# A change to a kernel

A Trainium2 kernel in raw Bass. Each change is traced through the code before it is run; then its result is given, and at the end why.

## The inputs

From the reference program:

~~~python
D_MODEL = 1024
BATCH = 1
SEQ = 1024
DEPTH = 2
HEAD_DIM = 64
N_HEADS = D_MODEL // HEAD_DIM
N_HEADS_A = N_HEADS // 2
N_HEADS_B = N_HEADS - N_HEADS_A
N_HEADS_C = N_HEADS
IDX_HEADS = 16
IDX_DIM = 64
TOPK_MAX = 256
DIL_PATTERNS = ((128, 1), (512, 4), (2048, 16))
Q_BLOCK = 128
D_FF = 2816
CONV_WIDTH = 3
P_DIM = 256
ROPE_THETA = 10000.0
EPS = 1e-6
N_EVEN = (DEPTH + 1) // 2
N_ODD = DEPTH // 2
EVEN_SPLITS = (N_HEADS_A * HEAD_DIM,) * 3 + (N_HEADS_A,) + (N_HEADS_B * HEAD_DIM,) * 3 + (IDX_HEADS * IDX_DIM, IDX_DIM, IDX_HEADS)
WIN_EVEN = int(sum(EVEN_SPLITS))
WIN_ODD = 3 * N_HEADS_C * HEAD_DIM
kernel_name = "fox_dsa_dilated_hybrid_trunk"
_drawn_inputs = setup_inputs
def setup_inputs(seed: int = 0) -> dict:
    key = jax.random.key(seed)
    ks = jax.random.split(key, 24)
    f32 = jnp.float32
    nrm = lambda k, shape, sc: jax.random.normal(k, shape, f32) * sc
    gain = lambda k, shape: 1.0 + 0.05 * jax.random.normal(k, shape, f32)
    return {
        "x": nrm(ks[0], (BATCH, SEQ, D_MODEL), 1.0),
        "p": nrm(ks[1], (DEPTH, BATCH, SEQ, P_DIM), 1.0),
        "norm_mix": gain(ks[2], (DEPTH, D_MODEL)),
        "w_in_even": nrm(ks[3], (N_EVEN, D_MODEL, WIN_EVEN), D_MODEL ** -0.5),
        "b_forget": 3.0 + 0.5 * jax.random.normal(ks[4], (N_EVEN, N_HEADS_A), f32),
        "q_norm_a": gain(ks[5], (N_EVEN, HEAD_DIM)),
        "k_norm_a": gain(ks[6], (N_EVEN, HEAD_DIM)),
        "q_norm_b": gain(ks[7], (N_EVEN, HEAD_DIM)),
        "k_norm_b": gain(ks[8], (N_EVEN, HEAD_DIM)),
        "w_in_odd": nrm(ks[9], (N_ODD, D_MODEL, WIN_ODD), D_MODEL ** -0.5),
        "q_norm_c": gain(ks[10], (N_ODD, HEAD_DIM)),
        "k_norm_c": gain(ks[11], (N_ODD, HEAD_DIM)),
        "w_out": nrm(ks[12], (DEPTH, D_MODEL, D_MODEL), 0.5 * D_MODEL ** -0.5),
        "norm_ffn": gain(ks[13], (DEPTH, D_MODEL)),
        "w_gate": nrm(ks[14], (DEPTH, D_MODEL, D_FF), D_MODEL ** -0.5),
        "w_up": nrm(ks[15], (DEPTH, D_MODEL, D_FF), D_MODEL ** -0.5),
        "conv_w": nrm(ks[16], (DEPTH, CONV_WIDTH, D_FF), CONV_WIDTH ** -0.5),
        "conv_b": nrm(ks[17], (DEPTH, D_FF), 0.02),
        "w_down": nrm(ks[18], (DEPTH, D_FF, D_MODEL), 0.5 * D_FF ** -0.5),
        "norm_ple": gain(ks[19], (DEPTH, D_MODEL)),
        "w_ple_gate": nrm(ks[20], (DEPTH, D_MODEL, D_MODEL), D_MODEL ** -0.5),
        "w_ple_proj": nrm(ks[21], (DEPTH, P_DIM, D_MODEL), 0.5 * P_DIM ** -0.5),
    }
def setup_inputs(seed=0):
    import zlib
    import numpy as np
    out = dict(_drawn_inputs(seed))
    spreads = {}
    factors = {'norm_mix': 4.154,
     'q_norm_a': 8.0,
     'k_norm_a': 8.0,
     'q_norm_b': 8.0,
     'k_norm_b': 8.0,
     'q_norm_c': 8.0,
     'k_norm_c': 8.0,
     'conv_b': 6.852,
     'norm_ple': 8.0}
    for name, (base, spread) in spreads.items():
        noise = np.random.default_rng([zlib.crc32(name.encode()), seed]).standard_normal(out[name].shape)
        drawn = base * np.exp(spread * noise) if base else spread * noise
        out[name] = __import__('jax').numpy.asarray(drawn.astype(out[name].dtype))
    for name, factor in factors.items():
        out[name] = (out[name] * factor).astype(out[name].dtype)
    return out
~~~

## The kernel

This version passes the check below. Parts that the changes do not touch are left out, as marked.

~~~python
from contextlib import ExitStack
import numpy as np
import concourse.bass as bass
from concourse import mybir
ALU = mybir.AluOpType
ACT = mybir.ActivationFunctionType
AX_X = mybir.AxisListType.X
F32 = mybir.dt.float32
F32R = mybir.dt.float32r
BF16 = mybir.dt.bfloat16
I32 = mybir.dt.int32
P = 128
D = 1024
SEQ = 1024
NT = SEQ // P
KD = D // P
HD = 64
FF = 2816
NFB = FF // P
PD = 256
IDXH = 16
TOPK = 256
TSEL = TOPK // P
EPS = 1e-6
NEG = -1e30
# ... lines 26 to 35 left out
    half = HD // 2
# ... lines 37 to 41 left out
    causal = np.where(dist >= 0, 0.0, NEG).astype(np.float32)
    mult = np.zeros(dist.shape)
# ... lines 44 to 46 left out
    fold = np.concatenate([np.tile(np.eye(HD), (2, 1)), np.zeros((P, HD))], 1)
    square = np.stack([np.eye(P), np.triu(np.ones((P, P))), np.ones((P, P)), fold]).astype(np.float32)
    bits = np.broadcast_to((1 << np.arange(30, -1, -1)).astype(np.int32), (P, 31))
    seen = (np.arange(P)[:, None] + P * np.arange(TSEL, NT)[None, :] + 1).astype(np.float32)
# ... lines 51 to 65 left out
    def sb(self, name, shape, dt=F32):
        return self.ctx.enter_context(self.nc.sbuf_tensor(f"{self.name}_{name}", shape, dt))
    def ps(self, name, shape, dt=F32):
        return self.ctx.enter_context(self.nc.psum_tensor(f"{self.name}_{name}", shape, dt))
    def sem(self, name):
        self.used.append(self.nc.alloc_semaphore(f"{self.name}_{name}"))
        return self.used[-1]
# ... lines 73 to 78 left out
def transpose_stage(nc, name, src, hi, lo, ident, kb, gain=None):
# ... lines 80 to 83 left out
    with Stage(nc, name) as st:
# ... lines 85 to 88 left out
        half = st.sb("half", [P, NT])
# ... lines 90 to 92 left out
        xn_ready, turned, hi_done, lo_done = (st.sem(n) for n in ("xn_ready", "turned", "hi_done", "lo_done"))
        block = st.block()
        def bank(t, h):
            return nbank * (t % 2) + h
        if gain is not None:
            @block.sync
            def _(sp):
# ... lines 100 to 102 left out
            def _(pool):
# ... lines 104 to 108 left out
        def _(act):
# ... lines 110 to 120 left out
        def _(dve):
# ... lines 122 to 135 left out
            for t in range(NT):
                if t + 1 < NT:
                    make(t + 1)
                for h in range(nbank):
                    dve.wait_ge(hi_done, nbank * t + h + 1)
                    dst = (slice(None), slice(h * nb, (h + 1) * nb), slice(t * P, (t + 1) * P))
# ... lines 142 to 144 left out
        def _(pe):
            for t in range(NT):
                pe.wait_ge(xn_ready, t + 1)
                for h in range(nbank):
                    if t >= 2:
                        pe.wait_ge(lo_done, nbank * (t - 2) + h + 1)
                    for k in range(nb):
                        col = (h * nb + k) * P
                        mm = pe.transpose(tp[:, bank(t, h), k * P:(k + 1) * P], xn[:, t % 2, col:col + P], ident)
                    mm.then_inc(turned, 1)
def dense_stage(nc, name, hi, lo, pieces, strip_w, chunks=2, store=None, resid=None, stats=None,
# ... lines 156 to 159 left out
    NB = 4
    stat_strips = len(rstd_strips)
    with Stage(nc, name) as st:
# ... lines 163 to 171 left out
        copied, squared, summed, rest_done = (st.sem(n) for n in ("copied", "squared", "summed", "rest_done"))
        stored = [st.sem(f"stored{b}") for b in range(2)]
        half = st.sb("half", [P, NT, strip_w // HD]) if stats is not None else None
# ... lines 175 to 184 left out
        def _(sp):
# ... lines 186 to 226 left out
        def _(act):
# ... lines 228 to 233 left out
            def body(s, b, w, w_next):
                if w_next:
                    split(s + 1, 1 - b, w_next)
                if store is not None:
                    for t in range(NT):
                        act.wait_ge(filled, NT * s + t + 1)
                        if not isinstance(s, int) or NT * s + t >= 2:
                            act.wait_ge(stored[t % 2], (s * (NT // 2) + (t // 2 + 1)) * 16)
                        if isinstance(s, int) and s in value_strips:
                            act.activation(vout[:, t % 2, :, 0, :], acc[:, t % NB, 0:w].rearrange("p (h d) -> p h d", d=HD),
                                           ACT.Copy).then_inc(copied, 1)
                            act.wait_ge(rest_done, NT * value_strips.index(s) + t + 1)
                            act.sem_inc(bank_free, 1)
                            continue
                        if stats is not None:
                            seen = NT * s + (t + 1) if not isinstance(s, int) else min(NT * s + t + 1, NT * stat_strips + 2)
                            act.wait_ge(squared, seen)
                        act.activation(out[:, t % 2, 0:w], acc[:, t % NB, 0:w], ACT.Copy).then_inc(copied, 1)
                        act.wait_ge(copied, NT * s + t + 1)
                        act.sem_inc(bank_free, 1)
            split(0, 0, widths[0])
            strips(act, body)
        @block.vector
        def _(dve):
            def split(s, b, w):
                for c in range(chunks):
                    dve.wait_ge(hi_ready, chunks * s + c + 1)
                    part = (slice(None), b, slice(c * kc, (c + 1) * kc), slice(0, w))
                    dve.tensor_tensor(w_lo[part], raw[:, c % 2, :, 0:w], w_hi[part].bitcast(F32), ALU.subtract).then_inc(lo_ready, 1)
            def body(s, b, w, w_next):
                if w_next:
                    split(s + 1, 1 - b, w_next)
                for t in range(NT):
                    if resid is not None:
                        dve.wait_ge(filled, NT * s + t + 1)
                        cols = resid[:, t, bass.ds(s * strip_w, w)]
                        dve.tensor_tensor(cols, acc[:, t % NB, 0:w], cols, ALU.add).then_inc(bank_free, 1)
                    if isinstance(s, int) and s in value_strips:
                        dve.wait_ge(copied, NT * s + t + 1)
                        dve.tensor_tensor(vout[:, t % 2, :, 1, :], acc[:, t % NB, 0:w].rearrange("p (h d) -> p h d", d=HD),
                                          vout[:, t % 2, :, 0, :].bitcast(F32), ALU.subtract).then_inc(rest_done, 1)
                    if stats is not None and (not isinstance(s, int) or s < stat_strips):
                        u = NT * s + t
                        dve.wait_ge(copied, u + 1)
                        dve.wait_ge(summed, u + 1)
                        dve.tensor_tensor(sq[:, 0:w], out[:, t % 2, 0:w], out[:, t % 2, 0:w], ALU.mult).then_inc(squared, 1)
                        dve.wait_ge(squared, u + 3)
                        g = w // HD
                        dve.tensor_reduce(stats[:, t, bass.ds(s * (strip_w // HD), g)],
                                          sq[:, 0:g * HD].rearrange("p (g d) -> p g d", d=HD), AX_X, ALU.add).then_inc(summed, 1)
            if stats is not None:
                dve.sem_inc(squared, 2)
                dve.sem_inc(summed, 1)
            split(0, 0, widths[0])
            strips(dve, body)
        if stats is not None:
            @block.gpsimd
            def _(pool):
                g = strip_w // HD
                pool.memset(half[:], -0.5).then_inc(rstd_step, 1)
                for n, s in enumerate(rstd_strips):
                    part = stats[:, :, s * g:(s + 1) * g]
                    pool.wait_ge(summed, NT * (s + 1) + 1)
                    pool.tensor_scalar(part, part, 1.0 / HD, EPS, ALU.mult, ALU.add).then_inc(rstd_step, 1)
# ... lines 298 to 301 left out
        def _(pe):
            def body(s, b, w, w_next):
                for t in range(NT):
                    pe.wait_ge(bank_free, NT * s + t + 1)
                    for k in range(KD):
                        if t == 0 and k % kc == 0:
                            pe.wait_ge(lo_ready, chunks * s + k // kc + 1)
                        mm = mm3(pe, acc[:, t % NB, 0:w], hi[:, k, t * P:(t + 1) * P], lo[:, k, t * P:(t + 1) * P],
                                 w_hi[:, b, k, 0:w], w_lo[:, b, k, 0:w], k == 0, k == KD - 1)
                    mm.then_inc(filled, 1)
                pe.wait_ge(filled, NT * (s + 1))
                pe.sem_inc(strip_done, 1)
            pe.sem_inc(bank_free, NB)
# ... lines 315 to 326 stand in the diff
        xn = st.sb("xn", [P, 2, NT, HD])
        stage = st.sb("stage", [P, 2, 2, NT, 2, HD])
        gains = st.sb("gains", [P, 2, HD])
        q2 = st.sb("q2", [P, 2, SEQ], F32R)
        kh = st.sb("kh", [P, 2, SEQ], F32R)
        kl = st.sb("kl", [P, 2, SEQ], F32R)
        if FOX:
            col = st.sb("col", [P, 2, NT])
            crow = st.sb("crow", [P, 2, SEQ])
            unit = st.sb("unit", [P, P], F32R)
            bar = st.sb("bar", [P, P], F32R)
        else:
            ra = st.sb("ra", [P, 2, NT, HD])
            rb = st.sb("rb", [P, 2, NT, HD])
            cs = st.sb("cs", [P, 2, NT, HD])
# ... lines 342 to 366 stand in the diff
            body(0, 0, True, False)
            with engine.Fori(0, LOOP) as j:
# ... lines 369 to 378 stand in the diff
                sp.dma_start(gains[:, i, :], g.partition_broadcast(P)).then_inc(tab_in, 16)
            if not FOX:
                for i in range(2):
                    sp.dma_start(cs[:, i, :, :], rope[i].rearrange("(t p) c -> p t c", p=P)).then_inc(tab_in, 16)
            def load(h, b):
                for i, at in enumerate((q_at, k_at)):
                    sp.dma_start(raw[:, b, i, :, :],
                                 proj[:, bass.ds(h * HD + at, HD)].rearrange("(t p) c -> p t c", p=P)).then_inc(raw_in[b], 16)
            def load_v(h, b):
                sp.dma_start(v[:, b, :, :].bitcast(F32),
                             vsplit[:, bass.ds(h * (2 * HD) + v_at, 2 * HD)].rearrange("(t p) c -> p t c", p=P)).then_inc(v_in[b], 16)
# ... lines 390 to 395 stand in the diff
                    load(2 * j + b + 2, b)
                    sp.wait_ge(pv_done, j * 24 + 12 * (b + 1))
                    load_v(2 * j + b + 2, b)
            for b in range(2):
                sp.wait_ge(v_in[b], 16 * (nh // 2))
        @block.gpsimd
        def _(pool):
            half = HD // 2
            pool.wait_ge(tab_in, 32 if FOX else 64)
            base = 0
            if not FOX:
                bc = lambda i, a, b: gains[:, i:i + 1, a:b].to_broadcast([P, NT, b - a])
                for i in range(2):
                    pool.tensor_tensor(cos_g[:, i, :, :], cs[:, 0, :, :], bc(i, 0, HD), ALU.mult).then_inc(pool_step, 1)
                    pool.tensor_tensor(sin_g[:, i, :, 0:half], cs[:, 1, :, 0:half], bc(i, half, HD), ALU.mult).then_inc(pool_step, 1)
                    pool.tensor_tensor(sin_g[:, i, :, half:HD], cs[:, 1, :, half:HD], bc(i, 0, half), ALU.mult).then_inc(pool_step, 1)
# ... lines 412 to 418 stand in the diff
                    pool.tensor_tensor(xn[:, i, :, :], raw[:, b, i, :, :],
# ... lines 420 to 427 stand in the diff
                                           gains[:, i:i + 1, :].unsqueeze(1).to_broadcast([P, NT, 2, HD]), ALU.mult).then_inc(pool_step, 1)
                    pool.tensor_copy(col[:, b, :], decay[:, :, bass.ds(h, 1)].rearrange("p t o -> p (t o)")).then_inc(pool_step, 1)
                    pool.wait_ge(pool_step, at + 5)
                else:
                    flat = lambda x: x[:, :, :, :].rearrange("p i t d -> p (i t) d")
                    pool.tensor_tensor(flat(ra), flat(xn), flat(cos_g), ALU.mult).then_inc(pool_step, 1)
                    pool.tensor_tensor(flat(rb)[:, :, 0:half], flat(xn)[:, :, half:HD], flat(sin_g)[:, :, 0:half], ALU.mult).then_inc(pool_step, 1)
                    pool.tensor_tensor(flat(rb)[:, :, half:HD], flat(xn)[:, :, 0:half], flat(sin_g)[:, :, half:HD], ALU.mult).then_inc(pool_step, 1)
                    pool.wait_ge(pool_step, at + 5)
                    twice = lambda x: flat(x).unsqueeze(2).to_broadcast([P, 2 * NT, 2, HD])
                    pool.tensor_tensor(stage[:, b, :, :, :, :].rearrange("p i t c d -> p (i t) c d"), twice(ra), twice(rb), ALU.add).then_inc(pool_step, 1)
# ... lines 439 to 592 stand in the diff
                    q = q2[:, b, t * P:(t + 1) * P]
                    barred = FOX and end == (t + 1) * P
                    pe.matmul(s, q, kl[:, b, at:end], start=True, stop=False)
                    mm = pe.matmul(s, q, kh[:, b, at:end], start=False, stop=not barred)
# ... lines 597 to 690 stand in the diff
        f = st.sb("f", [P, NT, nh])
        bias = st.sb("bias", [P, 1, nh])
        a = st.sb("a", [P, NT, nh])
        lf = st.sb("lf", [P, NT, nh])
        ps = st.ps("ps", [P, NT, nh])
        loaded, vstep, astep, sums = (st.sem(n) for n in ("loaded", "vstep", "astep", "sums"))
        block = st.block()
        @block.sync
        def _(sp):
            with nc.allow_non_contiguous_dma(reason="8 columns"):
                sp.dma_start(f[:], proj[:, F_AT:F_AT + nh].rearrange("(t p) c -> p t c", p=P)).then_inc(loaded, 16)
            sp.dma_start(bias[:, 0, :], b_forget.partition_broadcast(P)).then_inc(loaded, 16)
            sp.wait_ge(loaded, 32)
        @block.vector
        def _(dve):
# ... lines 706 to 711 left out
            link(dve.tensor_tensor(f[:], f[:], bias[:].to_broadcast([P, NT, nh]), ALU.add))
            dve.wait_ge(astep, 3)
            link(dve.scalar_tensor_tensor(lf[:], f[:], 0.0, a[:], ALU.min, ALU.subtract))
            dve.wait_ge(sums, 1)
            link(dve.tensor_scalar(decay[:], ps[:], -1.0 / SCALE, None, ALU.mult))
        @block.scalar
        def _(act):
# ... lines 719 to 725 left out
        def _(pe):
            pe.wait_ge(vstep, 2)
            for t in range(NT):
                for s in range(t):
                    pe.matmul(ps[:, t, :], square[:, 2, :], lf[:, s, :], start=(s == 0), stop=False)
                mm = pe.matmul(ps[:, t, :], square[:, 1, :], lf[:, t, :], start=(t == 0), stop=True)
            mm.then_inc(sums, 1)
def sel_at(t):
    return sum((s + 1) * P for s in range(TSEL, t))
SELW = sel_at(NT)
NSEL = NT - TSEL
def indexer_stage(nc, name, proj, rope, score, ident):
    T0 = TSEL
    QW = NSEL * P
    with Stage(nc, name) as st:
# ... lines 741 to 746 left out
        stage = st.sb("stage", [P, 2, NT, HD])
        q2 = st.sb("q2", [P, 2, QW], F32R)
        kh = st.sb("kh", [P, SEQ], F32R)
        kl = st.sb("kl", [P, SEQ], F32R)
        r = st.sb("r", [P, 2, SEQ])
        ps_s = st.ps("s", [P, 2, SEQ])
        ps_t = st.ps("t", [P, 2, 512])
        tab_in = st.sem("tab_in")
        raw_in = [st.sem(f"raw_in{b}") for b in range(2)]
        (dup_in, pool_step, raw_free, stage_ready, stage_free, turned, hi_done, lo_done, s_done, relu_done, acc_done, zeroed, s_free) = (
            st.sem(n) for n in ("dup_in", "pool_step", "raw_free", "stage_ready", "stage_free", "turned", "hi_done",
                                "lo_done", "s_done", "relu_done", "acc_done", "zeroed", "s_free"))
        seen = st.sem("seen")
# ... lines 760 to 769 left out
        def _(sp):
# ... lines 771 to 788 left out
        def _(pool):
# ... lines 790 to 812 left out
        def _(act):
# ... lines 814 to 817 left out
            def body(h, b, more):
                for t in range(T0, NT):
                    u = h * NSEL + (t - T0)
                    act.wait_ge(s_done, u + 1)
                    act.wait_ge(acc_done, u + 1)
                    act.activation(r[:, t % 2, 0:(t + 1) * P], ps_s[:, t % 2, 0:(t + 1) * P], ACT.Relu).then_inc(relu_done, 1)
                    if t - T0 < 2 and more:
                        hi_part(h + 1, 1 - b, t - T0)
# ... lines 826 to 832 left out
        def _(dve):
# ... lines 834 to 838 left out
            def body(h, b, more):
                for t in range(T0, NT):
                    u = h * NSEL + (t - T0)
                    cols = score[:, sel_at(t):sel_at(t + 1)]
                    dve.wait_ge(relu_done, u + 1)
                    dve.sem_inc(s_free, 1)
                    dve.scalar_tensor_tensor(cols, r[:, t % 2, 0:(t + 1) * P], wi[:, t, bass.ds(h, 1)], cols,
                                             ALU.mult, ALU.add).then_inc(acc_done, 1)
                    if t - T0 < 2 and more:
                        lo_part(h + 1, 1 - b, t - T0)
# ... lines 849 to 860 left out
        def _(pe):
            def turn(h, b, n):
                lo_t, hi_t = halves[n]
                if n == 0:
                    pe.wait_ge(stage_ready, h + 2)
                pe.wait_ge(lo_done, h * 2 + (1 + n))
                pe.sem_inc(seen, 1)
                for k in range(lo_t, hi_t):
                    mm = pe.transpose(ps_t[0:HD, n, (k - lo_t) * P:(k - lo_t + 1) * P], stage[:, b, k, :], ident)
                mm.then_inc(turned, 1)
                if n == 1:
                    pe.wait_ge(turned, h * 2 + 4)
                    pe.sem_inc(stage_free, 1)
            def body(h, b, more):
                pe.wait_ge(lo_done, h * 2 + 4)
                for t in range(T0, NT):
                    u = h * NSEL + (t - T0)
                    pe.wait_ge(s_free, u + 1)
                    for at in range(0, (t + 1) * P, 512):
                        end = min(at + 512, (t + 1) * P)
                        q = q2[:, b, (t - T0) * P:(t - T0 + 1) * P]
                        pe.matmul(ps_s[:, t % 2, at:end], q, kl[:, at:end], start=True, stop=False)
                        mm = pe.matmul(ps_s[:, t % 2, at:end], q, kh[:, at:end], start=False, stop=True)
                    mm.then_inc(s_done, 1)
                    if t - T0 < 2 and more:
                        turn(h + 1, 1 - b, t - T0)
            pe.sem_inc(s_free, 2)
            pe.wait_ge(stage_ready, 1)
            for n in range(2):
                for k in range(4):
                    mm = pe.transpose(ps_t[0:HD, n, k * P:(k + 1) * P], stage[:, 1, n * 4 + k, :], ident)
# ... lines 892 to 1043 left out
            def body(grp, last):
                for b in range(2):
                    for half in range(2):
                        unit(grp, b, half)
                    if not last:
                        act.wait_ge(gu_done, grp * 4 + (2 * b + 2))
                        split_gu(grp + 1, b)
                if not last:
                    act.wait_ge(group_done, grp + 2)
                    split_down(grp + 1)
# ... lines 1054 to 1081 left out
            def body(grp, last):
                for b in range(2):
                    for half in range(2):
                        unit(grp, b, half)
                    if not last and b == 0:
                        for n in range(2):
                            low(grp + 1, n)
                for t in range(NT):
                    for n in range(2):
                        dve.wait_ge(down_done, grp * 16 + (2 * t + n + 1))
                        cols = x[:, t, n * 512:(n + 1) * 512]
                        dve.tensor_tensor(cols, ps_d[:, (2 * t + n) % 4, :], cols, ALU.add).then_inc(added, 1)
                if not last:
                    for k in range(2, 6):
                        low(grp + 1, k)
# ... lines 1097 to 1230 left out
        ident = square[:, 0, :]
        fold = square[:, 3, 0:HD]
# ... lines 1233 to 1257 left out
                    merged = ms.sb("merged", [P, NT, D])
# ... lines 1259 to 1264 left out
                                decay = fs.sb("decay", [P, NT, 8])
# ... lines 1266 to 1276 left out
                                seen = ss.sb("seen", [P, NSEL])
# ... lines 1278 to 1306 left out
                p_hi = hs.sb("p_hi", [P, PD // P, SEQ], F32R)
                p_lo = hs.sb("p_lo", [P, PD // P, SEQ], F32R)
# ... lines 1309 to 1333 left out
~~~

## The check

Each version is built for the chip and then run in the instruction-level simulator with its race detector on. The run must end, and the outputs must be finite and agree with the reference within bounds. A version can fail by a data race, a semaphore race, a deadlock, NaN or inf, wrong values, a read of memory that it has not written, or a refusal by the build. The simulator fills memory that was never written with NaN and refuses most reads of bytes that still belong to an earlier tile. The race detector takes semaphore waits and drains, with what follows from them, as order. Queue order serves between TensorE's matmuls and transposes, except in the row-tile case below; on another engine it does not order a compute instruction's write after an earlier compute instruction's read, whatever the distance. It also counts as data races, when nothing orders them, two engines on one PSUM bank and 32-partition quadrant, reads included; two matmuls from different row tiles of one tiling mode into one bank and quadrant; and two Pool instructions in which different Q7 cores both read or both write the same 16 partitions, the cores being counted from each operand's start partition. A wait on an engine's compute instruction covers its earlier compute instructions. Most reads of SBUF or PSUM bytes last written under another tensor's name are refused, padding included.

## Change 1, to the kernel above

~~~diff
--- before.py
+++ after.py
@@ -315,12 +315,27 @@
             pe.sem_inc(strip_done, 1)
             strips(pe, body)
 def attention_stage(nc, name, proj, vsplit, q_at, k_at, v_at, nh, rope, q_gain, k_gain, rstd, q_grp, k_grp,
-                    masks, decay, merged, m_at, ident, fold, causal):
+                    masks, decay, merged, m_at, ident, fold, causal, mask_load=None):
     FOX = decay is not None
-    TURNS = 3 if FOX else 2
     ROWS = ((3, 2, 1, 0), (7, 6, 5, 4))
     KEYS = (4, 8)
     AT = [{t: sum(s + 1 for s in rows[:i]) * P for i, t in enumerate(rows)} for rows in ROWS]
+    turn0, turn1 = ([("k", 0), ("c", 0)], [("k", 1), ("c", 1)]) if FOX else ([("k", 0)], [("k", 1)])
+    ITEMS = ([("p", 0, 0), ("p", 0, 1), ("p", 0, 2), ("q", 0), ("p", 0, 3), ("f", 1)] + turn0
+             + [("p", 1, 0), ("p", 1, 1), ("p", 1, 2), ("q", 1), ("p", 1, 3), ("f", 0)] + turn1
+             + [("p", 1, 4), ("p", 1, 5), ("p", 1, 6), ("p", 1, 7)])
+    FIRST = [it for it in ITEMS if it[0] in "qkc"]
+    ROUNDED = [it for it in ITEMS if it[0] != "f"]
+    DRAINED = [it for it in ITEMS if it[0] != "c"]
+    N, N0, R, M, M0 = len(ITEMS), len(FIRST), len(ROUNDED), len(DRAINED), 4
+    LAST_IN_BANK = [max(n for n in range(N) if n % 3 == b) for b in range(3)]
+    LOGITS_AFTER = {("p", 1, 1): (1, 0, 0), ("q", 1): (1, 0, 1), ("f", 0): (1, 0, 2), ("p", 1, 4): (1, 0, 3),
+                    ("p", 1, 5): (1, 1, 0), ("p", 1, 7): (1, 1, 1), ("p", 0, 1): (0, 1, 2), ("q", 0): (0, 1, 3)}
+    EXPS_AFTER = {("q", 1): (1, 0, 0), ("k", 1): (1, 0, 1), ("p", 1, 4): (1, 0, 2), ("p", 1, 6): (1, 0, 3),
+                  ("p", 1, 7): (1, 1, 0), ("p", 0, 1): (0, 1, 1), ("q", 0): (0, 1, 2), ("p", 0, 3): (0, 1, 3)}
+    VALUES_AFTER = {("p", 0, 0): (-1, 1, 6), ("p", 0, 1): (-1, 1, 7), ("q", 0): (0, 0, 0), ("p", 0, 3): (0, 0, 1),
+                    ("f", 1): (0, 0, 2), ("k", 0): (0, 0, 3), ("p", 1, 2): (0, 1, 0), ("q", 1): (0, 1, 1),
+                    ("p", 1, 3): (0, 1, 2), ("k", 1): (0, 1, 3), ("p", 1, 6): (0, 1, 4), ("p", 1, 7): (0, 1, 5)}
     with Stage(nc, name) as st:
         v = st.sb("v", [P, 2, NT, 2 * HD], F32R)
         raw = st.sb("raw", [P, 2, 2, NT, HD])
@@ -342,25 +357,22 @@
             cos_g = st.sb("cos_g", [P, 2, NT, HD])
             sin_g = st.sb("sin_g", [P, 2, NT, HD])
         p = [st.sb("p_short", [P, 10 * P]), st.sb("p_long", [P, 26 * P])]
-        pt_hi = st.sb("pt_hi", [P, 2, 512], F32R)
-        pt_lo = st.sb("pt_lo", [P, 2, 512], F32R)
+        pt_hi = st.sb("pt_hi", [P, 4, 512], F32R)
+        pt_lo = st.sb("pt_lo", [P, 4, 512], F32R)
         o_sb = st.sb("o_sb", [P, 2, 512])
         nmax = st.sb("nmax", [P, 4])
         den = st.sb("den", [P, 2, 2, 4])
         rden = st.sb("rden", [P, 2, 4])
         ps_s = st.ps("s", [P, 2, SEQ])
-        ps_pt = st.ps("pt_ps", [P, 2, 512])
+        ring = st.ps("ring", [P, 3, 512])
         ps_o = st.ps("o", [P, 512])
-        ps_t = st.ps("t", [P, 512])
-        tab_in, pool_step, raw_free, stage_ready, const_ready = (
-            st.sem(n) for n in ("tab_in", "pool_step", "raw_free", "stage_ready", "const_ready"))
+        tab_in, pool_step, raw_free, stage_ready, const_ready, mask_in = (
+            st.sem(n) for n in ("tab_in", "pool_step", "raw_free", "stage_ready", "const_ready", "mask_in"))
         v_in = [st.sem(f"v_in{b}") for b in range(2)]
         raw_in = [st.sem(f"raw_in{b}") for b in range(2)]
-        turned, hi_done, lo_done, row_done = (st.sem(n) for n in ("turned", "hi_done", "lo_done", "row_done"))
+        turned, rounded, drained = (st.sem(n) for n in ("turned", "rounded", "drained"))
         s_done, max_done, exp_done = (st.sem(n) for n in ("s_done", "max_done", "exp_done"))
-        p_turned, p_hi_done, p_lo_done, pv_done = (st.sem(n) for n in ("p_turned", "p_hi_done", "p_lo_done", "pv_done"))
-        copied, folded, rden_ready, merged_done = (st.sem(n) for n in ("copied", "folded", "rden_ready", "merged_done"))
-        seen = st.sem("seen")
+        pv_done, copied, rden_ready, seen = (st.sem(n) for n in ("pv_done", "copied", "rden_ready", "seen"))
         block = st.block()
         LOOP = nh // 2 - 1
         def heads(engine, body):
@@ -369,10 +381,18 @@
                 body(2 * j + 1, 1, False, False)
                 body(2 * j + 2, 0, False, False)
             body(nh - 1, 1, False, True)
+        def present(item, last):
+            return not (last and item[0] in "qkc")
         def key_tile(h, g, k):
             return h * 12 + (4 * g + k)
         def row_tile(h, g, i):
             return h * 8 + (4 * g + i)
+        def nth(h, item):
+            return h * N + (N0 + ITEMS.index(item) + 1)
+        def nth_rounded(h, item):
+            return h * R + (N0 + ROUNDED.index(item) + 1)
+        def nth_drained(h, item):
+            return h * M + (M0 + DRAINED.index(item) + 1)
         @block.sync
         def _(sp):
             for i, g in enumerate((q_gain, k_gain)):
@@ -390,6 +410,8 @@
             for b in range(2):
                 load(b, b)
                 load_v(b, b)
+            if mask_load is not None:
+                sp.dma_start(*mask_load).then_inc(mask_in, 16)
             with sp.Fori(0, LOOP) as j:
                 for b in range(2):
                     sp.wait_ge(raw_free, 2 * j + b + 1)
@@ -412,7 +434,7 @@
                 base = 6
                 pool.wait_ge(pool_step, base)
             per_head = 5 if FOX else 6
-            def body(h, b, free):
+            def body(h, b, j):
                 at = h * per_head + base
                 pool.wait_ge(raw_in[b], (h - b) * 16 + 32)
                 for i, grp in enumerate((q_grp, k_grp)):
@@ -420,8 +442,8 @@
                                        rstd[:, :, bass.ds(h + grp, 1)].to_broadcast([P, NT, HD]), ALU.mult).then_inc(pool_step, 1)
                 pool.wait_ge(pool_step, at + 2)
                 pool.sem_inc(raw_free, 1)
-                if free:
-                    pool.wait_ge(turned, (h - 1) * (2 * TURNS))
+                if j is not None:
+                    pool.wait_ge(turned, j * (2 * N) + (N0 + b * N))
                 if FOX:
                     for i in range(2):
                         pool.tensor_tensor(stage[:, b, i, :, :, :], xn[:, i, :, :].unsqueeze(2).to_broadcast([P, NT, 2, HD]),
@@ -439,154 +461,157 @@
                     pool.wait_ge(pool_step, at + 6)
                 pool.sem_inc(stage_ready, 1)
             for b in range(2):
-                body(b, b, False)
+                body(b, b, None)
             with pool.Fori(0, LOOP) as j:
                 for b in range(2):
-                    body(2 * j + b + 2, b, True)
+                    body(2 * j + b + 2, b, j)
         @block.scalar
         def _(act):
-            def turn_hi(h, b, half, i):
+            def round_turn(item, b, bank):
+                kind, half = item
                 cols = slice(half * 512, half * 512 + 512)
-                act.wait_ge(turned, h * (2 * TURNS) + (TURNS * half + i + 1))
-                if i < 2:
-                    act.activation((q2, kh)[i][:, b, cols], ps_t[:], ACT.Copy).then_inc(hi_done, 1)
-                else:
-                    act.activation(crow[:, b, cols], ps_t[:], ACT.Copy).then_inc(row_done, 1)
+                dst = {"q": q2, "k": kh}[kind] if kind != "c" else crow
+                act.activation(dst[:, b, cols], ring[:, bank, :], ACT.Copy).then_inc(rounded, 1)
+            def round_p(item, bank):
+                _, g, k = item
+                c = max(k - 4 * g, 0) * P
+                slot = (4 * g + k) % 4
+                act.activation(pt_hi[:, slot, c:512], ring[:, bank, c:512], ACT.Copy).then_inc(rounded, 1)
             def exps(h, b, g, i):
                 t = ROWS[g][i]
                 w = (t + 1) * P
                 act.wait_ge(max_done, row_tile(h, g, i) + 1)
                 act.activation(p[g][:, AT[g][t]:AT[g][t] + w], ps_s[:, i % 2, 0:w], ACT.Exp, bias=nmax[:, i:i + 1], scale=-1.0,
                                accum_out=den[:, b, g, t % 4:t % 4 + 1]).then_inc(exp_done, 1)
-            def p_hi(h, g, k):
-                c = max(k - 4 * g, 0) * P
-                act.wait_ge(p_turned, key_tile(h, g, k) + 1)
-                act.activation(pt_hi[:, k % 2, c:512], ps_pt[:, k % 2, c:512], ACT.Copy).then_inc(p_hi_done, 1)
             def copy_out(h, g):
                 act.wait_ge(pv_done, key_tile(h, g, KEYS[g] - 1) + 1)
                 act.activation(o_sb[:, g, :], ps_o[:], ACT.Copy).then_inc(copied, 1)
             def body(h, b, first, last):
-                for k in range(4):
-                    p_hi(h, 0, k)
-                    if k == 0 and not first:
+                for n, item in enumerate(ITEMS):
+                    if not present(item, last):
+                        act.wait_ge(rounded, nth_rounded(h, item) - 1)
+                        act.sem_inc(rounded, 1)
+                    elif item[0] != "f":
+                        act.wait_ge(turned, nth(h, item))
+                        if item[0] == "p":
+                            round_p(item, n % 3)
+                        else:
+                            round_turn(item, 1 - b, n % 3)
+                    if item in EXPS_AFTER:
+                        ahead, g, i = EXPS_AFTER[item]
+                        if not (ahead and last):
+                            exps(h + ahead, 1 - b if ahead else b, g, i)
+                    if item == ("p", 0, 2) and not first:
                         copy_out(h - 1, 1)
-                    if k >= 1:
-                        exps(h, b, 1, k)
-                    if k >= 2 and not last:
-                        turn_hi(h + 1, 1 - b, 0, k - 2)
-                if FOX and not last:
-                    turn_hi(h + 1, 1 - b, 0, 2)
-                for k in range(8):
-                    p_hi(h, 1, k)
-                    if k == 0:
+                    if item == ("p", 1, 0):
                         copy_out(h, 0)
-                    if 2 <= k <= 5 and not last:
-                        exps(h + 1, 1 - b, 0, k - 2)
-                    if 2 <= k < 2 + TURNS and not last:
-                        turn_hi(h + 1, 1 - b, 1, k - 2)
                 if last:
                     copy_out(h, 1)
-                else:
-                    exps(h + 1, 1 - b, 1, 0)
             if FOX:
                 act.activation(unit[:], ident, ACT.Copy).then_inc(const_ready, 1)
                 act.activation(bar[:], causal, ACT.Copy).then_inc(const_ready, 1)
-            for half in range(2):
-                for i in range(TURNS):
-                    turn_hi(0, 0, half, i)
+            for n, item in enumerate(FIRST):
+                act.wait_ge(turned, n + 1)
+                round_turn(item, 0, n % 3)
             for i in range(4):
                 exps(0, 0, 0, i)
             exps(0, 0, 1, 0)
             heads(act, body)
         @block.vector
         def _(dve):
-            def turn_lo(h, b, half, i):
+            def rest_turn(item, b, bank):
+                kind, half = item
                 cols = slice(half * 512, half * 512 + 512)
-                dve.wait_ge(hi_done, h * 4 + (2 * half + i + 1))
-                if i == 0:
-                    dve.tensor_tensor(q2[HD:P, b, cols], ps_t[HD:P, :], q2[HD:P, b, cols].bitcast(F32), ALU.subtract).then_inc(lo_done, 1)
+                if kind == "q":
+                    dve.tensor_tensor(q2[HD:P, b, cols], ring[HD:P, bank, :], q2[HD:P, b, cols].bitcast(F32), ALU.subtract).then_inc(drained, 1)
                 else:
-                    dve.tensor_tensor(kl[:, b, cols], ps_t[:], kh[:, b, cols].bitcast(F32), ALU.subtract).then_inc(lo_done, 1)
+                    dve.tensor_tensor(kl[:, b, cols], ring[:, bank, :], kh[:, b, cols].bitcast(F32), ALU.subtract).then_inc(drained, 1)
+            def rest_p(item, bank):
+                _, g, k = item
+                c = max(k - 4 * g, 0) * P
+                slot = (4 * g + k) % 4
+                dve.tensor_tensor(pt_lo[:, slot, c:512], ring[:, bank, c:512], pt_hi[:, slot, c:512].bitcast(F32),
+                                  ALU.subtract).then_inc(drained, 1)
+            def normalise(h, b, g, bank):
+                dve.reciprocal(rden[:, g, :], den[:, b, g, :]).then_inc(rden_ready, 1)
+                dve.wait_ge(rden_ready, h * 2 + (g + 1))
+                dve.tensor_tensor(merged[:, 4 * g:4 * g + 4, bass.ds(h * HD + m_at, HD)],
+                                  ring[:, bank, 0:4 * HD].rearrange("p (t d) -> p t d", d=HD),
+                                  rden[:, g, :].unsqueeze(2).to_broadcast([P, 4, HD]), ALU.mult).then_inc(drained, 1)
             def row_max(h, b, g, i):
                 t = ROWS[g][i]
                 dve.wait_ge(s_done, row_tile(h, g, i) + 1)
-                if FOX:
-                    dve.wait_ge(row_done, h * 2 + (g + 1))
                 dve.sem_inc(seen, 1)
                 s = ps_s[:, i % 2, 0:(t + 1) * P]
                 dve.tensor_tensor_reduce(s, s, crow[:, b, 0:(t + 1) * P] if FOX else masks[t], -SCALE, 1e38, ALU.add, ALU.min,
                                          nmax[:, i:i + 1]).then_inc(max_done, 1)
-            def p_lo(h, g, k):
-                c = max(k - 4 * g, 0) * P
-                dve.wait_ge(p_hi_done, key_tile(h, g, k) + 1)
-                dve.tensor_tensor(pt_lo[:, k % 2, c:512], ps_pt[:, k % 2, c:512], pt_hi[:, k % 2, c:512].bitcast(F32),
-                                  ALU.subtract).then_inc(p_lo_done, 1)
-            def normalise(h, b, g):
-                dve.wait_ge(folded, h * 2 + (g + 1))
-                dve.reciprocal(rden[:, g, :], den[:, b, g, :]).then_inc(rden_ready, 1)
-                dve.wait_ge(rden_ready, h * 2 + (g + 1))
-                dve.tensor_tensor(merged[:, 4 * g:4 * g + 4, bass.ds(h * HD + m_at, HD)],
-                                  ps_t[:, 0:4 * HD].rearrange("p (t d) -> p t d", d=HD),
-                                  rden[:, g, :].unsqueeze(2).to_broadcast([P, 4, HD]), ALU.mult).then_inc(merged_done, 1)
             def body(h, b, first, last):
-                for k in range(4):
-                    p_lo(h, 0, k)
-                    if k < 3:
-                        row_max(h, b, 1, k + 1)
-                    if k == 1 and not first:
-                        normalise(h - 1, 1 - b, 1)
-                    if k >= 2 and not last:
-                        turn_lo(h + 1, 1 - b, 0, k - 2)
-                for k in range(8):
-                    p_lo(h, 1, k)
-                    if 1 <= k <= 4 and not last:
-                        row_max(h + 1, 1 - b, 0, k - 1)
-                    if k == 1:
-                        normalise(h, b, 0)
-                    if 2 <= k <= 3 and not last:
-                        turn_lo(h + 1, 1 - b, 1, k - 2)
-                    if k == 6 and not last:
-                        row_max(h + 1, 1 - b, 1, 0)
+                for n, item in enumerate(ITEMS):
+                    if item[0] == "f":
+                        if item[1] == 1 and first:
+                            dve.wait_ge(drained, nth_drained(h, item) - 1)
+                            dve.sem_inc(drained, 1)
+                        else:
+                            dve.wait_ge(turned, nth(h, item))
+                            if item[1] == 1:
+                                normalise(h - 1, 1 - b, 1, n % 3)
+                            else:
+                                normalise(h, b, 0, n % 3)
+                    elif item[0] == "c":
+                        pass
+                    elif not present(item, last):
+                        dve.wait_ge(drained, nth_drained(h, item) - 1)
+                        dve.sem_inc(drained, 1)
+                    else:
+                        dve.wait_ge(rounded, nth_rounded(h, item))
+                        if item[0] == "p":
+                            rest_p(item, n % 3)
+                        else:
+                            rest_turn(item, 1 - b, n % 3)
+                    if item in LOGITS_AFTER:
+                        ahead, g, i = LOGITS_AFTER[item]
+                        if not (ahead and last):
+                            if FOX and i == 0:
+                                dve.wait_ge(rounded, nth_rounded(h, turn0[-1] if g == 0 else turn1[-1]))
+                            row_max(h + ahead, 1 - b if ahead else b, g, i)
                 if last:
-                    normalise(h, b, 1)
-            for half in range(2):
-                for i in range(2):
-                    turn_lo(0, 0, half, i)
+                    dve.wait_ge(turned, nth(h, ITEMS[-1]) + 1)
+                    normalise(h, b, 1, N % 3)
+            for n, item in enumerate(FIRST):
+                dve.wait_ge(rounded, n + 1)
+                if item[0] != "c":
+                    rest_turn(item, 0, n % 3)
+            if mask_load is not None:
+                dve.wait_ge(mask_in, 16)
             for i in range(4):
                 row_max(0, 0, 0, i)
-            row_max(0, 0, 1, 0)
+            for i in range(2):
+                row_max(0, 0, 1, i)
             heads(dve, body)
         @block.tensor
         def _(pe):
-            def turn(h, b, half, i):
+            def turn(item, b, bank):
+                kind, half = item
                 for k in range(4):
                     t = half * 4 + k
-                    if i < 2:
-                        src = stage[:, b, i, t, :, :].rearrange("p c d -> p (c d)")
+                    if kind == "c":
+                        src = col[:, b, t:t + 1].to_broadcast([P, P])
                     else:
-                        src = col[:, b, t:t + 1].to_broadcast([P, P])
-                    mm = pe.transpose(ps_t[:, k * P:(k + 1) * P], src, ident)
+                        src = stage[:, b, "qk".index(kind), t, :, :].rearrange("p c d -> p (c d)")
+                    mm = pe.transpose(ring[:, bank, k * P:(k + 1) * P], src, ident)
                 mm.then_inc(turned, 1)
-            def turn_q(h, b, half):
-                pe.wait_ge(stage_ready, h + 1)
-                turn(h, b, half, 0)
-            def turn_k(h, b, half):
-                pe.wait_ge(lo_done, h * 4 + (2 * half + 1))
-                turn(h, b, half, 1)
-            def turn_c(h, b, half):
-                pe.wait_ge(lo_done, h * 4 + (2 * half + 2))
-                turn(h, b, half, 2)
-            def turns_taken(h, half):
-                if FOX:
-                    pe.wait_ge(row_done, h * 2 + (half + 1))
-                else:
-                    pe.wait_ge(lo_done, h * 4 + (2 * half + 2))
-            def logits(h, b, g, i, fresh=False):
+            def p_turn(item, bank):
+                _, g, k = item
+                for t in range(max(k, 4 * g), 4 * g + 4):
+                    c = t % 4 * P
+                    mm = pe.transpose(ring[:, bank, c:c + P], p[g][:, AT[g][t] + k * P:AT[g][t] + (k + 1) * P], ident)
+                mm.then_inc(turned, 1)
+            def fold_out(g, bank):
+                for i in range(4):
+                    mm = pe.matmul(ring[:, bank, i * HD:(i + 1) * HD], o_sb[:, g, i * P:(i + 1) * P], fold, start=True, stop=True)
+                mm.then_inc(turned, 1)
+            def logits(h, b, g, i):
                 t = ROWS[g][i]
-                if i == 0:
-                    pe.wait_ge(lo_done, h * 4 + (2 * g + 2))
-                if not fresh:
-                    pe.wait_ge(exp_done, row_tile(h, g, i) - 1)
                 for at in range(0, (t + 1) * P, 512):
                     end = min(at + 512, (t + 1) * P)
                     s = ps_s[:, i % 2, at:end]
@@ -597,94 +622,79 @@
                     if barred:
                         mm = pe.matmul(ps_s[:, i % 2, t * P:(t + 1) * P], unit[:], bar[:], start=False, stop=True)
                 mm.then_inc(s_done, 1)
-            def p_turn(h, g, k, first):
-                if k == 0:
-                    pe.wait_ge(exp_done, row_tile(h, g, 3) + 1)
-                if not (first and g == 0 and k < 2):
-                    pe.wait_ge(p_lo_done, key_tile(h, g, k) - 1)
-                for t in range(max(k, 4 * g), 4 * g + 4):
-                    c = t % 4 * P
-                    mm = pe.transpose(ps_pt[:, k % 2, c:c + P], p[g][:, AT[g][t] + k * P:AT[g][t] + (k + 1) * P], ident)
-                mm.then_inc(p_turned, 1)
-            def values(h, b, g, k, first=False):
+            def values(h, b, g, k):
                 c = max(k - 4 * g, 0) * P
-                if k == 0:
-                    if g == 0:
-                        pe.wait_ge(v_in[b], (h - b) * 8 + 16)
-                    if not (first and g == 0):
-                        pe.wait_ge(copied, h * 2 + g)
-                pe.wait_ge(p_lo_done, key_tile(h, g, k) + 1)
-                pe.matmul(ps_o[:, c:512], v[:, b, k, :], pt_lo[:, k % 2, c:512], start=(k == 0), stop=False)
-                pe.matmul(ps_o[:, c:512], v[:, b, k, :], pt_hi[:, k % 2, c:512], start=False,
+                slot = (4 * g + k) % 4
+                pe.matmul(ps_o[:, c:512], v[:, b, k, :], pt_lo[:, slot, c:512], start=(k == 0), stop=False)
+                pe.matmul(ps_o[:, c:512], v[:, b, k, :], pt_hi[:, slot, c:512], start=False,
                           stop=(k == KEYS[g] - 1)).then_inc(pv_done, 1)
-            def fold_out(h, g):
-                pe.wait_ge(copied, h * 2 + (g + 1))
-                for i in range(4):
-                    mm = pe.matmul(ps_t[:, i * HD:(i + 1) * HD], o_sb[:, g, i * P:(i + 1) * P], fold, start=True, stop=True)
-                mm.then_inc(folded, 1)
             def body(h, b, first, last):
-                for k in range(4):
-                    p_turn(h, 0, k, first)
-                    if k < 3:
-                        logits(h, b, 1, k + 1)
-                    if k == 0 and not first:
-                        values(h - 1, 1 - b, 1, 7)
-                    if k >= 1:
-                        values(h, b, 0, k - 1, first)
-                    if k == 1 and not first:
-                        turns_taken(h, 1)
-                        fold_out(h - 1, 1)
-                    if k == 2 and not last:
-                        if first:
-                            turns_taken(0, 1)
+                for n, item in enumerate(ITEMS):
+                    missing = item == ("f", 1) and first
+                    if missing or not present(item, last):
+                        pe.wait_ge(turned, nth(h, item) - 1)
+                        pe.sem_inc(turned, 1)
+                    else:
+                        if n >= 3 and ITEMS[n - 3][0] == "c":
+                            pe.wait_ge(rounded, nth_rounded(h, ITEMS[n - 3]))
+                        elif n >= 3:
+                            pe.wait_ge(drained, nth_drained(h, ITEMS[n - 3]))
+                        elif not first:
+                            pe.wait_ge(drained, nth_drained(h - 1, ITEMS[LAST_IN_BANK[n]]))
+                        if item[0] == "p":
+                            if item[2] == 0:
+                                pe.wait_ge(exp_done, row_tile(h, item[1], 3) + 1)
+                            p_turn(item, n % 3)
+                        elif item[0] == "f":
+                            of = h - 1 if item[1] == 1 else h
+                            pe.wait_ge(copied, of * 2 + (item[1] + 1))
+                            fold_out(item[1], n % 3)
                         else:
-                            pe.wait_ge(merged_done, h * 2)
-                        turn_q(h + 1, 1 - b, 0)
-                    if k == 3 and not last:
-                        turn_k(h + 1, 1 - b, 0)
-                if FOX and not last:
-                    turn_c(h + 1, 1 - b, 0)
-                for k in range(8):
-                    p_turn(h, 1, k, first)
-                    if 1 <= k <= 4 and not last:
-                        logits(h + 1, 1 - b, 0, k - 1)
-                    if k == 6 and not last:
-                        logits(h + 1, 1 - b, 1, 0)
-                    if k == 0:
-                        values(h, b, 0, 3)
-                    else:
-                        values(h, b, 1, k - 1)
-                    if k == 1:
-                        if last:
-                            pe.wait_ge(merged_done, h * 2)
-                        else:
-                            turns_taken(h + 1, 0)
-                        fold_out(h, 0)
-                    if k == 2 and not last:
-                        pe.wait_ge(merged_done, h * 2 + 1)
-                        turn_q(h + 1, 1 - b, 1)
-                    if k == 3 and not last:
-                        turn_k(h + 1, 1 - b, 1)
-                    if FOX and k == 4 and not last:
-                        turn_c(h + 1, 1 - b, 1)
+                            if item == ("q", 0):
+                                pe.wait_ge(stage_ready, h + 2)
+                            turn(item, 1 - b, n % 3)
+                    if item in LOGITS_AFTER:
+                        ahead, g, i = LOGITS_AFTER[item]
+                        if not (ahead and last):
+                            if ahead and i == 0:
+                                pe.wait_ge(drained, nth_drained(h, ("k", g)))
+                            pe.wait_ge(exp_done, row_tile(h + ahead, g, i) - 1)
+                            logits(h + ahead, 1 - b if ahead else b, g, i)
+                    if item in VALUES_AFTER:
+                        back, g, k = VALUES_AFTER[item]
+                        if not (back and first):
+                            of, buf = (h - 1, 1 - b) if back else (h, b)
+                            if k == 0:
+                                if g == 0:
+                                    pe.wait_ge(v_in[b], (h - b) * 8 + 16)
+                                if not (first and g == 0):
+                                    pe.wait_ge(copied, h * 2 + g)
+                            pe.wait_ge(drained, nth_drained(of, ("p", g, k)))
+                            values(of, buf, g, k)
                 if last:
-                    values(h, b, 1, 7)
-                    pe.wait_ge(merged_done, h * 2 + 1)
-                    fold_out(h, 1)
+                    for k in (6, 7):
+                        pe.wait_ge(drained, nth_drained(h, ("p", 1, k)))
+                        values(h, b, 1, k)
+                    pe.wait_ge(copied, h * 2 + 2)
+                    fold_out(1, N % 3)
             if FOX:
                 pe.wait_ge(const_ready, 2)
-            turn_q(0, 0, 0)
-            turn_k(0, 0, 0)
-            if FOX:
-                turn_c(0, 0, 0)
-            turns_taken(0, 0)
-            turn_q(0, 0, 1)
-            turn_k(0, 0, 1)
-            if FOX:
-                turn_c(0, 0, 1)
+            pe.wait_ge(stage_ready, 1)
+            for n, item in enumerate(FIRST):
+                if n >= 3 and FIRST[n - 3][0] == "c":
+                    pe.wait_ge(rounded, n - 2)
+                elif n >= 3:
+                    pe.wait_ge(drained, sum(it[0] != "c" for it in FIRST[:n - 2]))
+                turn(item, 0, n % 3)
+            pe.wait_ge(drained, M0)
+            pe.wait_ge(rounded, N0)
             for i in range(4):
-                logits(0, 0, 0, i, fresh=i < 2)
-            logits(0, 0, 1, 0)
+                if i >= 2:
+                    pe.wait_ge(exp_done, i - 1)
+                logits(0, 0, 0, i)
+            for i in range(2):
+                pe.wait_ge(exp_done, i + 3)
+                logits(0, 0, 1, i)
             heads(pe, body)
 def decay_stage(nc, name, proj, b_forget, square, decay, nh):
     with Stage(nc, name) as st:
~~~

### Trace

1. The diff, hunk by hunk.
- Signature: adds `mask_load=None` and the tables `ITEMS`, `FIRST`, `ROUNDED`, `DRAINED`, `LOGITS_AFTER`, `EXPS_AFTER`, `VALUES_AFTER`.
- Buffers: `pt_hi` and `pt_lo` go from 2 to 4 slots; `ps_pt` and `ps_t` become `ring` [P,3,512].
- Semaphores: `turned`, `rounded`, `drained` replace eight counters; `mask_in` is new.
- Helpers: `nth`, `nth_rounded`, `nth_drained`, `present`.
- SP: an optional mask load. Pool: the stage guard on `turned` now waits for `j * (2 * N) + (N0 + b * N)`.
- ACT, DVE, PE: bodies walk `ITEMS`, using bank `n % 3`.

2. Sizes. PSUM is `s` 4 banks + `ring` 3 + `o` 1 = 8, against 4+2+1+1 before. Each ring row is 2048 bytes, one bank. SBUF grows by 2·2·512·4 = 8192 bytes per partition. The callers' live tensors are left out, so the total cannot be formed. No printed call passes `mask_load`, and the callers are not in the diff, so the default None keeps both mask branches off.

3. Item numbers with FOX: p00 0, p01 1, p02 2, q0 3, p03 4, f1 5, k0 6, c0 7, p10 8, p11 9, p12 10, q1 11, p13 12, f0 13, k1 14, c1 15, p14 to p17 16 to 19. N=20, N0=6, R=18 (no f), M=18 (no c), M0=4. Without FOX: N=18, N0=4, R=16, M=18. The prologue raises `turned` and `rounded` by N0 and `drained` by 4 (q0, k0, q1, k1), matching the helpers. Every body's walk over `ITEMS` then raises them by N, R and M if absent items are counted too.

4. Absent items: can a manual increment overtake an earlier one? PE runs `pe.wait_ge(turned, nth(h, item) - 1)` before `pe.sem_inc(turned, 1)`; ACT and DVE do likewise for `rounded` and `drained`. In the last body k0 and c0 are two successive wait-and-increment pairs on PE. DVE passes over c, as `DRAINED` does; ACT passes over f, as `ROUNDED` does. Each semaphore has one incrementing engine, and each manual step waits for the full count before it.

5. Ring reuse. Item n waits for item n-3: `drained` normally, `rounded` when that item is c. FOX p12 (10) waits on c0's `rounded`; p16 (18) on c1's. DVE's `drained` follows `rounded`, so it covers ACT's read too. Items 0, 1, 2 of a later head wait for `LAST_IN_BANK` = 18, 19, 17, all p items. Prologue with FOX: q1 needs drained 1, k1 drained 2, c1 rounded 3, correct. The final fold uses bank 2 (FOX) or 0 after waiting for p17's drain, the last of all. No two engines meet on a ring bank.

6. `pt` slots: ACT's `round_p` has no wait on `pv_done`. Can it overwrite a slot PE still reads? ACT waits on `turned` of its item, and that PE instruction follows earlier matmuls; the Trainium skill's tensor page says MATMULs start and complete in program order. Slot (4g+k)%4 was last used four key tiles earlier. p10's slot was read by values (0,0), placed after q0; p11's after p03; p12's after f1; p13's after k0; p14's after p12; p15's after q1; p16's after p13; p17's after k1. In the next body, p00's slot was read after p16, p01's after p17, p02's after p00, p03's after p01. Each use precedes the new turn. DVE writes `pt_lo` after `rounded`, so it inherits that order.

7. `q2`, `kh`, `kl`, `crow`: body h writes buffer 1-b, last read for head h-1. Its last logits (1,3) sit after q0 of body h-1, before the `turned` ACT waits on. For `crow`, row_max (1,3) of h-1 was met by ACT through `max_done`. Readers: group 0 logits come after p11 and wait for k0's drain; group 1 after p15 and wait for k1's. Row 3 needs only columns 0:512. DVE waits `rounded` for c0 or c1 at i = 0. Prologue rows follow DVE's wait on all FIRST items.

8. `ps_s`, `nmax`, `p`, `den`. Logits tile u waits for exp_done ≥ u-1, so tile u-2 of its slot is done. Prologue waits are 1, 2 for i=2,3, then 3, 4 for group 1's first two. Exps run (1,1),(1,2),(1,3),(0,0)…(0,3),(1,0), in tile order. `p_short` is rewritten after q1, when ACT has waited past p03's turn; `p_long` after p17's turn. `den[:,1-b,1]` is rewritten at p17 behind row_max (1,0), which follows DVE's f1 read.

9. `o_sb`, `ps_o`, `rden`. `copied` is 2h after head h-1 group 1 (ACT at p02), 2h+1 after group 0 (at p10). f1 waits 2h, f0 2h+1; values k=0 wait 2h+g. PE issues (h-1,1,7) after p01, before ACT needs it. Does `rden` allow a write after a same-engine read? For each f, DVE waits on its fold's `turned`; PE had waited on later drains than the previous same-group normalise. Ordered. `rden_ready` runs 1, 2, 3 in that order.

10. Stage and loads. Pool rewrites `stage[b]` for head 2j+b+2 after `turned` ≥ 40j+6+20b (FOX), exactly the end of body 2j+b-1, where the old contents were turned; j=0, b=0 gives 6, the prologue. PE waits `stage_ready` h+2 at q0. `load_v` waits 12(2j+b+1) value tiles, the whole head; `v_in` for head 2 is 32.

11. Deadlock, middle body. PE: p00, values (1,6), p01, logits (1,2), which needs exp (1,0) from the previous body's p17. q0's logits (1,3) needs exp (1,1), ACT after p01, whose max DVE took last body. ACT at q0 needs max (1,2), DVE after p01. p10 needs exp (1,3), ACT after p03. p11's logits needs exp (1,2). f0's logits (0,2) needs exp (0,0), after q1, whose max came at p11. p14's needs exp (0,1), after k1. p15's needs exp (0,2), after p14. p17's logits (1,1) needs exp (0,3), after p16, with its max at p14. Every dependency points back. Without FOX, p11 waits for f1's drain and p15 for f0's; nothing turns forward. First body: f1 is stepped by PE and DVE alike. Last body: current-head logits and exps still run at the absent q0, then (1,6), (1,7), copy, fold and normalise close it.

12. Unwritten reads: `p_turn` writes from column max(k-4g,0)·P, where `round_p` and `rest_p` begin; normalise reads 256 columns, the four folds' 4·64. Operands keep their former kinds and engines, with no Pool access to PSUM.

13. Weighing. No fault was traced. The riskiest access is ACT's `pt_hi` overwrite, closed by `act.wait_ge(turned, nth(h, item))` behind values already queued on PE. The remaining doubt is the 8 KiB growth against an unseen total. The forecast is that the version passes.

Verdict before the run: it passes the check (chance of passing: 84 in 100).

### Result

The version passed the check. It also gave the right result on a Trainium2 chip.

## Why change 1 passed

A near version failed with a semaphore race:

~~~text
SemaphoreRace: DVE (I-3419) increments semaphore 117:l0foxa_drained from 2 to 3 and is not ordered after PE (I-3891)'s wait for it >= 1, which can be met by DVE (I-3415) (incremented it to 1) and also by this update: on hardware the wait may pass after either.
~~~

From that version to this one (the hunks that bear on the fault; 6 others are left out):

~~~diff
--- before.py
+++ after.py
@@ -519,8 +525,6 @@
                 if kind == "q":
                     dve.tensor_tensor(q2[HD:P, b, cols], ring[HD:P, bank, :], q2[HD:P, b, cols].bitcast(F32), ALU.subtract).then_inc(drained, 1)
-                elif kind == "k":
+                else:
                     dve.tensor_tensor(kl[:, b, cols], ring[:, bank, :], kh[:, b, cols].bitcast(F32), ALU.subtract).then_inc(drained, 1)
-                else:
-                    dve.sem_inc(drained, 1)
             def rest_p(item, bank):
                 _, g, k = item
@@ -546,4 +550,5 @@
                     if item[0] == "f":
                         if item[1] == 1 and first:
+                            dve.wait_ge(drained, nth_drained(h, item) - 1)
                             dve.sem_inc(drained, 1)
                         else:
@@ -553,5 +558,10 @@
                             else:
                                 normalise(h, b, 0, n % 3)
-                    elif present(item, last):
+                    elif item[0] == "c":
+                        pass
+                    elif not present(item, last):
+                        dve.wait_ge(drained, nth_drained(h, item) - 1)
+                        dve.sem_inc(drained, 1)
+                    else:
                         dve.wait_ge(rounded, nth_rounded(h, item))
                         if item[0] == "p":
@@ -559,9 +569,9 @@
                         else:
                             rest_turn(item, 1 - b, n % 3)
-                    elif last:
-                        dve.sem_inc(drained, 1)
                     if item in LOGITS_AFTER:
                         ahead, g, i = LOGITS_AFTER[item]
                         if not (ahead and last):
+                            if FOX and i == 0:
+                                dve.wait_ge(rounded, nth_rounded(h, turn0[-1] if g == 0 else turn1[-1]))
                             row_max(h + ahead, 1 - b if ahead else b, g, i)
                 if last:
@@ -570,5 +580,6 @@
             for n, item in enumerate(FIRST):
                 dve.wait_ge(rounded, n + 1)
-                rest_turn(item, 0, n % 3)
+                if item[0] != "c":
+                    rest_turn(item, 0, n % 3)
             if mask_load is not None:
                 dve.wait_ge(mask_in, 16)
@@ -669,8 +682,11 @@
             pe.wait_ge(stage_ready, 1)
             for n, item in enumerate(FIRST):
-                if n >= 3:
-                    pe.wait_ge(drained, n - 2)
+                if n >= 3 and FIRST[n - 3][0] == "c":
+                    pe.wait_ge(rounded, n - 2)
+                elif n >= 3:
+                    pe.wait_ge(drained, sum(it[0] != "c" for it in FIRST[:n - 2]))
                 turn(item, 0, n % 3)
-            pe.wait_ge(drained, N0)
+            pe.wait_ge(drained, M0)
+            pe.wait_ge(rounded, N0)
             for i in range(4):
                 if i >= 2:
~~~

The likeliest break was the shared `drained` counter. In the near version the `c` item had no Vector work, so `rest_turn` ran a bare `dve.sem_inc(drained, 1)`. In the prologue that is the step from 2 to 3. It waited only on `rounded`, not on the subtracts of `q0` and `k0`.

The Trainium skill's PSUM page says that a sequencer increment can fire while an earlier engine instruction is still in flight. PE's wait for `drained` at 1, `n - 2` for `q1`, could therefore be met without the `q0` subtract. That is the message's complaint: I-3415 or I-3419 can satisfy the wait. PE could then overwrite ring bank 0 while Vector still reads it. That corruption was not run.

Here `c` items give `drained` nothing: `if item[0] != "c":` in the prologue and `pass` in the body. Each drain that remains in the prologue rides on its `tensor_tensor`. PE waits on `rounded` where item n-3, the ring bank's previous user, was a `c`. Bare increments that remain for absent items follow `dve.wait_ge(drained, nth_drained(h, item) - 1)`, so none can stand in for an unfinished one. The deciding rule comes from the message; the skill page supplies the mechanism.

The trace in hindsight. Step 4 decided it: it asked whether a manual increment can overtake an earlier one and closed that with the wait for the full count before each. Steps 3 and 5 recount correctly: N=20, R=18, M=18 with FOX, and prologue waits of drained 1, drained 2 and rounded 3. Step 2 could not form the SBUF total because the callers' tensors are left out; the pass settles that the 8192 extra bytes fit. The chip run also gave the right result.

To carry over. Where a counter is padded with bare increments for skipped items, check that each one is ordered after the earlier engine-attached increments on that counter, or after the waits that count them, since the sequencer can issue it while they are still in flight.
